# A change to a kernel

A Trainium2 kernel in raw Bass. Each change is traced through the code before it is run; then its result is given, and at the end why.

## The inputs

From the reference program:

~~~python
D_MODEL = 1024
BATCH = 1
SEQ = 1024
DEPTH = 1
CHUNK = 64
RNN_WIDTH = 1024
RNN_HEADS = 8
RNN_HEAD_DIM = RNN_WIDTH // RNN_HEADS
CONV_WIDTH = 4
LRU_C = 8.0
SGU_WIDTH = 1024
SGU_GROUPS = 8
SGU_GROUP_DIM = SGU_WIDTH // SGU_GROUPS
SGU_BLOCK = 2 * CHUNK
D_FF = 3 * D_MODEL
FFN_CONV_WIDTH = 3
N_BRANCHES = 2
N_MOD = 6
EPS = 1e-6
IN_COLS = 2 * RNN_WIDTH + 2 * SGU_WIDTH + N_BRANCHES * D_MODEL
kernel_name = "hybrid_rglru_sgu_convffn_block"
_drawn_inputs = setup_inputs
def setup_inputs(seed: int = 0) -> dict:
    key = jax.random.key(seed)
    ks = jax.random.split(key, 26)
    def nrm(k, shape, scale):
        return jax.random.normal(k, shape, jnp.float32) * scale
    a_c = jax.random.uniform(ks[12], (DEPTH, RNN_WIDTH), jnp.float32, 0.9, 0.999)
    s = a_c ** (1.0 / LRU_C)
    lru_lambda = jnp.log(s) - jnp.log1p(-s)
    return {
        "x": nrm(ks[0], (BATCH, SEQ, D_MODEL), 1.0),
        "c": nrm(ks[1], (BATCH, D_MODEL), 1.0),
        "w_ada": nrm(ks[2], (DEPTH, D_MODEL, N_MOD * D_MODEL), D_MODEL ** -0.5),
        "b_ada": nrm(ks[3], (DEPTH, N_MOD * D_MODEL), 0.02),
        "norm_mix_g": 1.0 + nrm(ks[4], (DEPTH, D_MODEL), 0.05),
        "w_in": nrm(ks[5], (DEPTH, D_MODEL, IN_COLS), D_MODEL ** -0.5),
        "rnn_conv_w": nrm(ks[6], (DEPTH, CONV_WIDTH, RNN_WIDTH), CONV_WIDTH ** -0.5),
        "rnn_conv_b": nrm(ks[7], (DEPTH, RNN_WIDTH), 0.02),
        "lru_w_a": nrm(ks[8], (DEPTH, RNN_HEADS, RNN_HEAD_DIM, RNN_HEAD_DIM), RNN_HEAD_DIM ** -0.5),
        "lru_b_a": nrm(ks[9], (DEPTH, RNN_WIDTH), 0.02),
        "lru_w_x": nrm(ks[10], (DEPTH, RNN_HEADS, RNN_HEAD_DIM, RNN_HEAD_DIM), RNN_HEAD_DIM ** -0.5),
        "lru_b_x": nrm(ks[11], (DEPTH, RNN_WIDTH), 0.02),
        "lru_lambda": lru_lambda,
        "sgu_ln_g": 1.0 + nrm(ks[13], (DEPTH, SGU_WIDTH), 0.05),
        "sgu_ln_b": nrm(ks[14], (DEPTH, SGU_WIDTH), 0.02),
        "sgu_w_s": nrm(ks[15], (DEPTH, SGU_GROUPS, SGU_BLOCK, SGU_BLOCK), SGU_BLOCK ** -0.5),
        "sgu_b_s": 1.0 + nrm(ks[16], (DEPTH, SGU_GROUPS, SGU_BLOCK), 0.1),
        "w_branch_a": nrm(ks[17], (DEPTH, RNN_WIDTH, D_MODEL), RNN_WIDTH ** -0.5),
        "w_branch_b": nrm(ks[18], (DEPTH, SGU_WIDTH, D_MODEL), SGU_WIDTH ** -0.5),
        "w_out": nrm(ks[19], (DEPTH, D_MODEL, D_MODEL), D_MODEL ** -0.5),
        "norm_ffn_g": 1.0 + nrm(ks[20], (DEPTH, D_MODEL), 0.05),
        "w_up": nrm(ks[21], (DEPTH, D_MODEL, 2 * D_FF), D_MODEL ** -0.5),
        "ffn_conv_w": nrm(ks[22], (DEPTH, FFN_CONV_WIDTH, 2 * D_FF), FFN_CONV_WIDTH ** -0.5),
        "ffn_conv_b": nrm(ks[23], (DEPTH, 2 * D_FF), 0.02),
        "w_down": nrm(ks[24], (DEPTH, D_FF, D_MODEL), D_FF ** -0.5),
        "norm_final_g": 1.0 + nrm(ks[25], (D_MODEL,), 0.05),
    }
def setup_inputs(seed=0):
    import zlib
    import numpy as np
    out = dict(_drawn_inputs(seed))
    spreads = {}
    factors = {'lru_b_a': 38.301,
     'lru_b_x': 8.0,
     'sgu_ln_g': 6.996,
     'sgu_ln_b': 28.588,
     'ffn_conv_b': 6.072,
     'rnn_conv_b': 3.577,
     'sgu_b_s': 3.564,
     'norm_ffn_g': 2.725}
    for name, (base, spread) in spreads.items():
        noise = np.random.default_rng([zlib.crc32(name.encode()), seed]).standard_normal(out[name].shape)
        drawn = base * np.exp(spread * noise) if base else spread * noise
        out[name] = __import__('jax').numpy.asarray(drawn.astype(out[name].dtype))
    for name, factor in factors.items():
        out[name] = (out[name] * factor).astype(out[name].dtype)
    return out
~~~

## The kernel

This version passes the check below. Parts that the changes do not touch are left out, as marked.

~~~python
from contextlib import ExitStack
import concourse.bass as bass
from concourse import mybir
F32 = mybir.dt.float32
F32R = mybir.dt.float32r
ALU = mybir.AluOpType
ACT = mybir.ActivationFunctionType
AX = mybir.AxisListType.X
P = 128
HALF = 512
EPS = 1e-6
LRU_C = 8.0
def build(nc, a, out):
    _, S, D = a["x"].shape
    KT = D // P
    NB = S // P
    G = a["sgu_w_s"].shape[1]
# ... lines 18 to 31 left out
    for t, rows in enumerate(ROWS):
        at = 0
# ... lines 34 to 47 left out
    w_in, w_ada, w_up, w_down = (tiles_of(x) for x in ("w_in", "w_ada", "w_up", "w_down"))
# ... lines 49 to 54 left out
    with ExitStack() as ctx:
        def sem(name):
            return ctx.enter_context(nc.semaphore(name))
        BASE = (nc.sbuf_base + 31) // 32 * 32
        KB = 1024
        TILE = 4 * S
        OFF = {}
        at = BASE
# ... lines 63 to 68 left out
        def place(name, shape, dt, region, offset=0):
            return nc.alloc_sbuf_tensor_at(name, [P] + shape, dt, offset=OFF[region] + offset)
        QUAD = 8 * HALF * 4
        KH = KT // 2
# ... lines 73 to 101 left out
        gg = [place(f"gg{i}", [S], F32, "X", (4 + i) * TILE) for i in range(2)]
        th, m2 = (place(n, [S], F32, "X", (6 + i) * TILE) for i, n in enumerate(("th", "m2")))
        la_a = place("la_a", [S], F32, "H", 3 * QUAD)
        ti = [place(f"ti{i}", [S], F32, "H", 3 * QUAD + (1 + i) * TILE) for i in range(2)]
        bd_raw = place("bd_raw", [2, P], F32, "BD")
        bd_split = place("bd_split", [2, 2, P], F32R, "BD", 2 * P * 4)
# ... lines 108 to 114 stand in the diff
        ya_split = place("ya_split", [KT, 2, S], F32R, "H")
        ya_raw = [place("ya_raw0", [KH, S], F32, "H", 3 * QUAD), place("ya_raw1", [KH, S], F32, "Y")]
        yb_split = [place(f"yb_split{k}", [2, S], F32R, "Y", ((1 + k // 2) % 4) * QUAD + k % 2 * 2 * TILE) for k in range(KT)]
        merged_split = place("merged_split", [KT, 2, S], F32R, "H")
        xT = place("xT", [KT, S], F32, "X")
        mt = place("mt", [S], F32, "T", 3 * TILE)
        to1q, to2q, to3q, to4q = (quad(f"to{i + 1}q", "Y", at * QUAD) for i, at in enumerate((1, 2, 3, 0)))
# ... lines 122 to 130 stand in the diff
        hidw = [place(f"hidw{i}", [2, S], F32, r, o) for i, (r, o) in enumerate(HID_AT)]
        part_b = [place(f"part_b{i}", [2, HALF], F32R, r, o) for i, (r, o) in enumerate(HID_AT)]
        part_t = [place(f"part_t{i}", [2, HALF], F32R, r, o) for i, (r, o) in enumerate(HID_AT)]
        raw_t = [place(f"raw_t{i}", [2, HALF], F32, r, o) for i, (r, o) in enumerate(HID_AT)]
        part_3 = [place(f"part_3{i}", [2, HALF], F32R, r, o + TILE) for i, (r, o) in enumerate(HID_AT)]
# ... lines 136 to 159 left out
        ident = const("ident", [P])
        ones = const("ones", [P])
        mod = const("mod", [6 * KT])
# ... lines 163 to 165 left out
        cact = const("cact", [KT])
# ... lines 167 to 181 left out
        def C(name, i=0, n=1):
            c0 = col[name] + i
            return pc[:, c0:c0 + n]
        XSLOT = (1, 2, 3)
        SCALE_PARTS = (0, 2)
        PE_ROWS = ((0, 1, 2, 4), (3, 4, 5), (), ())
        COPIER = (1, 1, 0, 1, 1, 1, 1, 1)
        ps = [ctx.enter_context(nc.psum_tensor(f"ps{i}", [P, 2, HALF], F32)) for i in range(4)]
        def flat(t):
            return t[:, :, :].rearrange("p h t -> p (h t)")
        def blocks(t):
            return t[:, :, :].rearrange("p h (b t) -> p (h b) t", t=P)
        consts_made, eps_made, param_T, param_col = sem("consts_made"), sem("eps_made"), sem("param_T"), sem("param_col")
        x_landed = [sem(f"x_landed{i}") for i in range(4)]
        rows_landed = [sem(f"rows_landed{i}") for i in range(2)]
        ada_landed = [[sem(f"ada_landed{p}_{i}") for i in range(2)] for p in range(4)]
        xT_psum, xT_copied = sem("xT_psum"), [sem("xT_copied_act"), sem("xT_copied_dve")]
        x_squared, x_root, x_diag, x_rbc = sem("x_squared"), sem("x_root"), sem("x_diag"), sem("x_rbc")
        vch, silu_t, cact_ready, lam_e, lru_consts = (sem(x) for x in ("vector_step", "silu_t", "cact_ready", "lam_e", "lru_consts"))
        rbc_kept, acc_ready, row_sum, row_ready, cols_ready, s1_ready, shift_ready = (
            sem(x) for x in ("rbc_kept", "acc_ready", "row_sum", "row_ready", "cols_ready", "s1_ready", "shift_ready"))
        tn_ready, norm_hi, norm_lo, spilled = sem("tn_ready"), sem("norm_hi"), sem("norm_lo"), sem("spilled")
        u_made, sum_hi, sum_lo = sem("u_made"), sem("sum_hi"), sem("sum_lo")
        f_hi, f_lo, used = sem("f_hi"), sem("f_lo"), sem("used")
        raw_land = [sem(f"raw_land{i}") for i in range(6)]
        s_made, snapped, joined = sem("s_made"), sem("snapped"), sem("joined")
        bd_landed, bd_hi, bd_lo, bd_done = (sem(x) for x in ("bd_landed", "bd_hi", "bd_lo", "bd_done"))
        tap0, conv_done, xc_hi, xc_lo = (sem(x) for x in ("tap0", "conv_done", "xc_hi", "xc_lo"))
        gelu_done, gates_read, ach, th_ready, w1_ready = (sem(x) for x in ("gelu_done", "gates_read", "scalar_step", "th_ready", "w1_ready"))
        m2_ready, msq_ready, tail_step, scanned, y_ready = (sem(x) for x in ("m2_ready", "msq_ready", "tail_step", "scanned", "y_ready"))
        ya_spilled = [sem(f"ya_spilled{i}") for i in range(2)]
# ... lines 213 to 225 stand in the diff
        x2_half, sq2_half, q2_half = sem("x2_half"), sem("sq2_half"), sem("q2_half")
        half_done = sem("half_done")
        ss_ready, ss_root, diag_ready, rbc_ready, nt_ready = (
            sem(x) for x in ("ss_ready", "ss_root", "diag_ready", "rbc_ready", "nt_ready"))
        dsh_ready, t_made = sem("dsh_ready"), sem("t_made")
        tap0ab, taps_done = sem("tap0ab"), sem("taps_done")
        ga_ready, g_ready, hid_hi, hid_lo = (sem(x) for x in ("ga_ready", "g_ready", "hid_hi", "hid_lo"))
        part_raw, part_hi, part_lo = sem("part_raw"), sem("part_hi"), sem("part_lo")
        part_out = [sem(f"part_{n}_out") for n in ("b", "t", "3")]
        block_landed = [sem(f"block_landed{i}") for i in range(7)]
        tile_done, down_used, fin_ready, sqf_ready, qf_added = (
            sem(x) for x in ("tile_done", "down_used", "fin_ready", "sqf_ready", "qf_added"))
        o_psum, o_act, o_dve, stored = (sem(x) for x in ("o_psum", "o_act", "o_dve", "stored"))
        H = [slice(h * HALF, (h + 1) * HALF) for h in range(2)]
        HB = NB // 2
        SEQ = [("G", 0), ("G", 1)] + [("R", m) for m in range(KT)] + [("ZV", i) for i in range(4)]
# ... lines 242 to 250 left out
        SEQ += [("M", 0)] + [("D", (KT // 2) * c + i) for c in range(len(CHUNKS)) for i in range(KT // 2)] + [("L", 0)]
        PLAIN = 2
        LATE = (PLAIN + 1, PLAIN + 3)
        ND = KT + KT * len(CHUNKS)
        assert CHUNKS[-1][1] == NP
# ... lines 256 to 263 stand in the diff
            return t // 2 + KH * (t % 2)
        def left_of(item):
            if item[0] in "ML":
                return [f"D{i}" for i in range(4)]
            if item in (("U", 0), ("B", 3)):
# ... lines 269 to 278 left out
        for item in SEQ:
            first_op[item] = n_ops
            names, own, loads[item] = left_of(item), {}, []
            for name in ("A11", "A21", "A22", "A12") if len(names) == 7 else names:
                slot, freed_by = spare.pop(0)
# ... lines 284 to 286 left out
            if len(names) == 7:
                slot, freed_by = spare.pop(0)
# ... lines 289 to 320 left out
            return part_raw, 4 * j + ("t1", "t2", "t3", "t4").index(part) + 1
        def part_landed(j, part):
# ... lines 323 to 331 stand in the diff
            kind, u = SEQ[pos]
            if kind == "G":
                return tg_ready, 2 * u + tile + 1
            if kind == "R":
                return (gelu_done if tile else conv_done), u + 1
            if kind in ("ZV", "ZU", "A", "B"):
                return {"ZV": zv_ready, "ZU": zu_ready, "A": ma_done, "B": mb_done}[kind], 2 * u + tile + 1
            if kind == "O":
                return x2_ready, 2 * u + tile + 1
            if kind == "M":
                return down_used, KT - 1 + tile
            if kind == "D":
                return down_used, KT + 2 * u + tile + 1
            return taps_done, 2 * u + tile + 1
# ... lines 346 to 349 left out
        ya_keep = nc.dram_tensor("ya_keep", (P, KT, S), F32, kind="Internal").ap()
# ... lines 351 to 354 left out
        def _(sp):
            def cols(w, c):
                return w[:, :, c:c + P]
            def load_rows(t):
                for name, n in ROWS[t]:
                    c0 = col[name] - t * P
# ... lines 361 to 363 left out
            def load_modulation(p):
                c0 = (D if p in SCALE_PARTS else 0) + p // 2 * HALF
                for i, k in enumerate((slice(0, KH), slice(KH, KT))):
                    sp.dma_start(ada_w[p][:, k, :], w_ada[:, k, c0:c0 + HALF]).then_inc(ada_landed[p][i], 16)
            def weights(pos, start=0, stop=4):
                kind, u = item = SEQ[pos]
                for name, slot, freed_by in loads[item][start:stop]:
                    if freed_by is not None:
                        sp.wait_ge(f_lo, freed_by + 1)
                    if kind in "ML":
                        i = int(name[1])
                        src = w_down[:, 2 * NP + (2 if kind == "L" else 0) + i % 2, i // 2 * HALF:(i // 2 + 1) * HALF]
                        dst = raw[slot][:, :, :].rearrange("p k c -> p (k c)")
                    elif kind == "D":
                        (k0, k1), m = CHUNKS[u // (KT // 2)], 2 * (u % (KT // 2)) + int(name[1]) - 1
                        src = w_down.rearrange("p (k t) c -> p t k c", t=2)[:, int(name[2]) - 1, k0:k1, m * P:(m + 1) * P]
                        dst = raw[slot][:, 0:k1 - k0, :]
                    else:
                        row, half = int(name[1]) - 1, int(name[2]) - 1
                        w, c0 = {"R": (w_in, row * D + u * P), "ZU": (w_in, 2 * D + (2 * u + row) * P),
                                 "ZV": (w_in, 3 * D + (2 * u + row) * P), "G": (w_in, 4 * D + (2 * (u if u > 1 else name[0] == "B") + row) * P),
                                 "A": (w_pa, (u + KH * row) * P), "B": (w_pb, (u + KH * row) * P),
                                 "O": (w_o, (2 * u + row) * P), "U": (w_up, (u + row * FT) * P)}[kind]
                        src, dst = w[:, KH * half:KH * half + KH, c0:c0 + P], raw[slot][:, :, :]
                    sp.dma_start(dst, src).then_inc(raw_land[slot], 16)
# ... lines 389 to 397 left out
            def gate_back(i):
                for s in range(2):
                    if i == 0:
                        sp.wait_ge(yb_ready, KT)
                        sp.wait_ge(tg_spilled[s], 16 * (7 if s else 9))
                    else:
# ... lines 404 to 419 stand in the diff
            load_x(2)
            load_x(3)
# ... lines 422 to 427 left out
            weights(0, 3, 4)
            load_modulation(3)
            weights(1)
            for e in range(2):
                sp.wait_ge(xT_copied[e], COPIER.count(e))
            sp.dma_start(x_keep[:, :, :], x0T[:, :, :]).then_inc(spilled, 16)
# ... lines 434 to 440 stand in the diff
                if pos > 2:
# ... lines 442 to 457 stand in the diff
                m = prev_unit(now, "R", 2)
                if m is not None:
                    sp.wait_ge(y_ready, m + 1)
                    sp.dma_start(ya_keep[:, m, :], ti[m % 2][:, :]).then_inc(ya_spilled[m % 2], 16)
                if SEQ[now] == ("R", KT - 1):
                    sp.wait_ge(tg_spilled[0], 48)
                    sp.dma_start(ws_raw[:, :, :], w_s).then_inc(ws_landed, 16)
                if SEQ[now] == ("ZV", 1):
                    sp.wait_ge(ya_spilled[0], 16 * KT // 2)
# ... lines 467 to 477 stand in the diff
                if SEQ[now] == ("O", 0):
                    sp.wait_ge(spilled, 16)
                    sp.wait_ge(mg_lo, KT)
                    for i, (ks, part) in enumerate(((slice(0, 2), "t3"), (slice(2, KH), "t3_last"), (slice(KH, KT), "t4_last"))):
                        sp.wait_ge(sum_lo, IN_LO + O_ORDER.index(part) + 1)
                        sp.dma_start(xT[:, ks, :], x_keep[:, ks, :]).then_inc(x_landed[i], 16)
# ... lines 484 to 541 left out
        def _(pool):
# ... lines 543 to 547 left out
            def weight_sums(item, parts=(0, 1)):
                n0, at = first_op[item], s_slots[item]
# ... lines 550 to 593 left out
        def _(pe):
            PRODUCTS = ((0, 0), (0, 1), (1, 0))
            def token_sums(psum, h, q=q):
                for j in range(HB):
                    last = nc.tensor.matmul(psum[:, j:j + 1], q[:, h * HALF + j * P:h * HALF + (j + 1) * P],
# ... lines 599 to 611 left out
            for i in range(NB):
# ... lines 613 to 616 left out
                for m in range(KT):
                    last = nc.tensor.transpose(blocks(ps[XSLOT[i % 3]])[:, m, :], xtok[:, i, m * P:(m + 1) * P], ident[:, :])
# ... lines 619 to 623 left out
            for t in range(1, len(ROWS)):
                last = param_columns(t)
            last.then_inc(param_T, 1)
            pe.wait_ge(cact_ready, 1)
            def column_sums(acc, n, psum):
                for j in range(n):
                    last = nc.tensor.matmul(psum[:, j:j + 1], acc[:, j * P:(j + 1) * P], ones[:, 0:1], start=True, stop=True)
                return last
            ROW_IN = (ps[3], ps[2])
            COLS = ps[3][:, 1, :]
# ... lines 634 to 644 left out
            def row_to_columns(p):
                pe.wait_ge(row_ready, p + 1)
                for j in range(KH):
                    last = nc.tensor.matmul(COLS[:, KH * p + j:KH * p + j + 1], mod_row[0:1, j * P:(j + 1) * P], ones[0:1, 0:1],
# ... lines 649 to 672 left out
            def set_free(pos, tile):
                if pos < 2:
                    return
                pe.wait_ge(*outputs_read(pos - 2, tile))
                now = pos - 1
# ... lines 678 to 680 left out
                if b is not None:
                    pe.wait_ge(mixed_ready if tile else vhat_ready, b + 1)
                if tile == 0 and SEQ[now] == ("ZV", 1):
                    pe.wait_ge(ws_ready, 1)
# ... lines 685 to 691 stand in the diff
                                            start=(first and w == 0 and x == 0), stop=(last and w == 1),
                                            skip_group_check=onto)
                return done
            def product7(bank, n, right, onto=False, row_ready=None):
# ... lines 696 to 791 left out
            def block_diag(m, banks):
# ... lines 793 to 795 left out
                for j in range(2):
                    for w, x in PRODUCTS:
                        for h in range(2):
                            last = nc.tensor.matmul(banks[j][:, h, :], bd_split[:, w, j, :], xc_split[:, x, H[h]],
                                                    start=(w == 0 and x == 0), stop=(w == 1))
                    last.then_inc(bd_done, 1)
            def between(pos, w):
                past = BANKS[(pos - 1) % 2]
# ... lines 804 to 806 left out
                if SEQ[pos] == ("ZV", 1) and w == 2:
                    pe.wait_ge(*outputs_read(pos - 1, 0))
                    pe.wait_ge(ws_masked, 1)
                    for g in range(G):
                        last = nc.tensor.transpose(blocks(past[0])[:, g, :], ws_raw[:, g, :], ident[:, :])
                    last.then_inc(ws_psum, 1)
                if SEQ[pos] == ("ZV", 2) and w == 2:
                    pe.wait_ge(*outputs_read(pos - 1, 0))
                    pe.wait_ge(ws_ready, 1)
                    for h in range(2):
# ... lines 817 to 829 stand in the diff
                        pe.wait_ge(vhat_ready, b + 1)
                        pe.wait_ge(sbias_ready, 1)
                        for g in range(G):
                            last = nc.tensor.matmul(blocks(past[1])[:, g, :], vhat[:, g, :], wsT[:, g, :], start=True, stop=True)
                        last.then_inc(mix_psum, 1)
            first_gates()
            for pos in range(2, AT["A", 0]):
                unit(pos, 0 if pos == 2 else None, between)
            def branch_free(pos):
                def free(s):
                    set_free(pos, s)
# ... lines 841 to 848 stand in the diff
            def branch_b(k, x, h):
                return yb_split[k][:, x, H[h]]
# ... lines 851 to 969 left out
            def middle_down(m, pos):
                n0 = first_op["M", 0]
                bank = BANKS[pos % 2][m % 2]
# ... lines 973 to 1015 left out
            def out_block(i):
# ... lines 1017 to 1027 left out
                for m in range(KT):
                    if i % HB == 0:
                        pe.wait_ge(fin_ready, KT * (i // HB) + m + 1)
                    last = nc.tensor.transpose(blocks(psum)[:, m, :], fin[:, m, i * P:(i + 1) * P], ident[:, :])
# ... lines 1032 to 1050 left out
        def _(act):
            epsc = eps_t[:, 0:1]
            def hi(n):
                slot, landed, count = slot_of[n]
# ... lines 1055 to 1225 left out
            def v_gelu(pos, s):
# ... lines 1227 to 1230 left out
                elif m < 4:
                    act.wait_ge(w1_ready, KT)
                else:
# ... lines 1234 to 1245 stand in the diff
            def u_gelu(pos, s):
                m = 2 * SEQ[pos][1] + s
# ... lines 1248 to 1250 left out
                else:
                    act.wait_ge(yb_ready, m - 1)
                nc.scalar.activation(tg[s][:, :], flat(BANKS[pos % 2][s]), ACT.Gelu_apprx_tanh).then_inc(zu_ready, 1)
            def ya_high(k):
                act.wait_ge(kept_back[k // KH], 16)
                if k < 6:
                    act.wait_ge(*used_at[first_op["ZU", 3] + (1, 2, 4)[k // 2]])
                else:
                    act.wait_ge(ya_lo, KH)
                nc.scalar.activation(ya_split[:, k, 0, :], ya_raw[k // KH][:, k % KH, :], ACT.Copy).then_inc(ya_hi, 1)
            def yb_high(k):
                act.wait_ge(yb_ready, k + 1)
# ... lines 1263 to 1276 left out
            for pos in range(2, AT["A", 0]):
# ... lines 1278 to 1281 left out
                for w in range(7):
# ... lines 1283 to 1286 left out
                    if w == 0:
                        if SEQ[pos] == ("ZV", 1):
                            snap(pos, 0)
                        if m is not None:
# ... lines 1291 to 1298 stand in the diff
                        if pos == 2:
                            u_high(2)
                        if b is not None:
                            deviation(b)
                        if SEQ[pos] == ("ZU", 3):
                            ya_high(0)
                            ya_high(1)
# ... lines 1306 to 1313 stand in the diff
                        if SEQ[pos] == ("ZV", 1):
                            act.wait_ge(ws_psum, 1)
                            nc.scalar.activation(wsT[:, :, :], blocks(BANKS[(pos - 1) % 2][0]), ACT.Copy).then_inc(ws_ready, 1)
                    if w == 5:
                        if SEQ[pos] == ("ZU", 3):
# ... lines 1319 to 1329 left out
                    if m is not None and w == 6:
                        hi(n0 + 9)
                    if w == 6 and kind != "R":
                        OUT[kind](pos, 0)
# ... lines 1334 to 1342 stand in the diff
                n0 = first_op[kind, i]
                for w in range(4):
                    if SEQ[pos] == ("A", 0):
# ... lines 1346 to 1448 left out
            def tap(u, s, pos):
                n0, slot = first_op["U", u], hid_slot(u)
# ... lines 1451 to 1467 left out
            def hid_high(u):
                slot = hid_slot(u)
# ... lines 1470 to 1604 left out
        def _(dve):
# ... lines 1606 to 1665 left out
            def mod_pieces(p, ks):
                acc, mine = part_acc[p], [k for k in range(KT) if k not in PE_ROWS[p]]
# ... lines 1668 to 1677 left out
            def mod_columns(p):
                dve.wait_ge(cols_ready, p + 1)
                c0 = (KT if p in SCALE_PARTS else 0) + p // 2 * KH
                return V.tensor_tensor(mod[:, c0:c0 + KH], ps[3][:, 1, KH * p:KH * p + KH], C("b_ada", c0, KH), ALU.add)
# ... lines 1682 to 1707 left out
            def u_low(i):
# ... lines 1709 to 1715 left out
                else:
                    for k in range(KH):
                        bias = mod[:, KH + k:KH + k + 1] if i == 1 else dsh1[:, k:k + 1]
                        dve.wait_ge(sum_hi, (KH + 1) * (i - 1) + k + 2)
                        last = V.scalar_tensor_tensor(dst[:, 1, k, :], src[:, k, :], bias, dst[:, 0, k, :].bitcast(F32),
# ... lines 1721 to 1802 left out
                dve.wait_ge(w1_ready, m + 1)
                V.tensor_tensor(ti[m % 2][:, :], ti[m % 2][:, :], m2[:, :], ALU.mult).then_inc(tail_step, 1)
# ... lines 1805 to 1810 stand in the diff
                step(V.bn_stats(stats[:, 1, :], bank[:, 1, :]))
                V.bn_aggr(mv[:, :], stats[:, :, :].rearrange("p a b -> p (a b)")).then_inc(var_ready, 1)
            def v_norm(b, bank):
                dve.wait_ge(sd_ready, b + 1)
                step(V.reciprocal(rsd[:, :], sd[:, :]))
                V.tensor_scalar(vhat[:, :, :], blocks(bank), mv[:, 0:1], rsd[:, 0:1], ALU.subtract, ALU.mult)\
                 .then_inc(vhat_ready, 1)
            def mix_out(b, bank):
                dve.wait_ge(mix_psum, b + 1)
                step(V.tensor_tensor(blocks(bank), blocks(bank),
                                     pc[:, col["sgu_ln_g"]:col["sgu_ln_g"] + G].unsqueeze(2).to_broadcast([P, G, P]), ALU.mult))
                V.tensor_tensor(vv[:, :, b * P:(b + 1) * P], blocks(bank), sbias[:, :, :], ALU.add).then_inc(mixed_ready, 1)
            def mix_bias(bank):
                dve.wait_ge(r_psum, 1)
                dve.wait_ge(ws_landed, 32)
                for g in range(G):
                    last = V.scalar_tensor_tensor(sbias[:, g, :], blocks(bank)[:, g, :], C("sgu_ln_b", g), sbias[:, g, :],
# ... lines 1828 to 1841 left out
            for pos in range(2, AT["A", 0]):
# ... lines 1843 to 1846 left out
                past = BANKS[(pos - 1) % 2]
                for w in range(7):
# ... lines 1849 to 1882 left out
                    if item == ("ZU", 1) and w == 6:
                        yb_mul(0)
                        yb_mul(1)
                    if item in (("ZU", 2), ("ZU", 3)) and w < 2:
                        yb_mul(2 * item[1] - 2 + w)
# ... lines 1888 to 1912 stand in the diff
                m = row_of(t)
                dve.wait_ge(*branch_end("A", t))
                dve.wait_ge(tg_back[t % 2], 16 * (t // 2 + 1))
                dve.wait_ge(yb_lo, m + 1)
                V.scalar_tensor_tensor(xT[:, m, :], tg[t % 2][:, :], 1.0, flat(BANKS[AT["A", t // 2] % 2][t % 2]),
                                       ALU.add, ALU.mult).then_inc(ma_done, 1)
            def gate_b(t):
                m = row_of(t)
                dve.wait_ge(*branch_end("B", t))
# ... lines 1922 to 1924 left out
                step(V.scalar_tensor_tensor(mt[:, :], tg[t % 2][:, :], 1.0, flat(BANKS[AT["B", t // 2] % 2][t % 2]),
                                            ALU.add, ALU.mult))
# ... lines 1927 to 1944 left out
            for pos in range(AT["A", 0], AT["B", 3]):
# ... lines 1946 to 1948 left out
                for w in range(4):
# ... lines 1950 to 1960 left out
                    if SEQ[pos] == ("A", 0):
                        for k in ((0, 1), (2, 3, 4), (5, 6, 7), ())[w]:
                            yb_low(k)
                    if w == 2 and pos in SUMS_AT:
# ... lines 1965 to 1972 stand in the diff
                        ada_piece(3, 2 * w + 1)
                    if w == 2 and not (kind == "B" and i):
                        gate(2 * i)
                    if kind == "B" and i and w == 0:
# ... lines 1977 to 1983 left out
            def proj_sums(i, part):
                n0, at = first_op["O", i], s_slots["O", i]
                made = 4 * block_unit["O", i]
                a11, a21, a22, a12, s1 = (raw[at[x][0]][:, :, :] for x in ("A11", "A21", "A22", "A12", "S1"))
                if part == 0:
                    dve.wait_ge(f_lo, at["S1"][1] + 1)
# ... lines 1990 to 2082 left out
            def first_proj(pos, n0):
# ... lines 2084 to 2089 left out
                merged_sum(xT[:, KT - 1, H[0]], xT[:, KT - 1, H[0]], to2_last[:, :])
                to_low("t4")
                join(pos, 0)
# ... lines 2093 to 2099 stand in the diff
                proj_sums(1, 0)
                proj_sums(1, 1)
                lo(n0 + 8)
# ... lines 2103 to 2205 left out
            def hid_low(u):
                slot = hid_slot(u)
# ... lines 2208 to 2413 left out
~~~

## The check

Each version is built for the chip and then run in the instruction-level simulator with its race detector on. The run must end, and the outputs must be finite and agree with the reference within bounds. A version can fail by a data race, a semaphore race, a deadlock, NaN or inf, wrong values, a read of memory that it has not written, or a refusal by the build. The simulator fills memory that was never written with NaN and refuses most reads of bytes that still belong to an earlier tile.

## Change 1, to the kernel above

~~~diff
--- before.py
+++ after.py
@@ -108,7 +108,6 @@
         vv = place("vv", [KT, S], F32, "X")
         tg = [place(f"tg{i}", [S], F32, "T", (1 + i) * TILE) for i in range(2)]
         ws_raw = place("ws_raw", [G, P], F32, "T", 1 * TILE)
-        vstage = place("vstage", [G, P], F32, "H", 3 * QUAD)
         sbias = place("sbias", [G, P], F32, "H", 3 * QUAD + TILE)
         vhat = place("vhat", [G, P], F32, "H", 3 * QUAD + 2 * TILE)
         wsT = place("wsT", [G, P], F32, "H", 3 * QUAD + 3 * TILE)
@@ -122,9 +121,11 @@
         to2_last = place("to2_last", [HALF], F32, "T", 3 * TILE)
         snap_o1, snap_o5 = (place(n, [HALF], F32, "T", TILE + i * 4 * HALF) for i, n in enumerate(("snap_o1", "snap_o5")))
         sq_o = place("sq_o", [S], F32, "T", 2 * TILE)
-        ada_ring = [[place("ada_ring0", [D], F32, "X", 6 * TILE), place("ada_ring1", [D], F32, "T", 3 * TILE)],
-                    [place(f"ada_ring{2 + i}", [D], F32, "H", 3 * QUAD + at * TILE) for i, at in enumerate((0, 1, 3))]]
-        ada_acc = [place("ada_acc0", [D], F32, "X", 7 * TILE), place("ada_acc1", [D], F32, "H", 3 * QUAD + 2 * TILE)]
+        ada_ring = [place(f"ada_ring{i}", [D], F32, "H", 3 * QUAD + at * TILE) for i, at in enumerate((0, 1, 3))]
+        ada_acc = place("ada_acc", [D], F32, "H", 3 * QUAD + 2 * TILE)
+        QC = 2 * P
+        quarter_ring = [place(f"quarter_ring{i}", [QC], F32, "H", 3 * QUAD + i * 4 * QC) for i in range(4)]
+        quarter_acc = place("quarter_acc", [QC], F32, "BD", 2 * KB)
         n22, n12 = (place(n, [KH, HALF], F32, "H", (i + 1) * QUAD) for i, n in enumerate(("n22", "n12")))
         HID_AT = [("H", 3 * QUAD), ("H", 3 * QUAD + QUAD // 2), ("T", TILE), ("H", 0)]
         hid = [place(f"hid{i}", [2, S], F32R, r, o) for i, (r, o) in enumerate(HID_AT)]
@@ -213,13 +214,13 @@
         tg_ready, tg_spilled, tg_back = sem("tg_ready"), [sem(f"tg_spilled{i}") for i in range(2)], [sem(f"tg_back{i}") for i in range(2)]
         zv_ready, ws_landed, ws_masked, ws_psum, ws_ready = (sem(x) for x in ("zv_ready", "ws_landed", "ws_masked", "ws_psum", "ws_ready"))
         r_psum, sbias_ready = sem("r_psum"), sem("sbias_ready")
-        staged, v_psum, var_ready, sd_ready, vhat_ready, mix_psum, mixed_ready, zu_ready, yb_ready = (
-            sem(x) for x in ("staged", "v_psum", "var_ready", "sd_ready", "vhat_ready", "mix_psum", "mixed_ready",
+        v_psum, var_ready, sd_ready, vhat_ready, mix_psum, mixed_ready, zu_ready, yb_ready = (
+            sem(x) for x in ("v_psum", "var_ready", "sd_ready", "vhat_ready", "mix_psum", "mixed_ready",
                              "zu_ready", "yb_ready"))
         kept_back, ya_hi, ya_lo = [sem(f"kept_back{i}") for i in range(2)], sem("ya_hi"), sem("ya_lo")
         yb_hi, yb_lo, ma_done, mb_done, mg_hi, mg_lo = (
             sem(x) for x in ("yb_hi", "yb_lo", "ma_done", "mb_done", "mg_hi", "mg_lo"))
-        ring_landed, ring_used = [sem(f"ring_landed{s}") for s in range(3)], sem("ring_used")
+        ring_landed, ring_used = [sem(f"ring_landed{s}") for s in range(4)], sem("ring_used")
         ada_sum, ada_psum, mod_ready = (
             sem(x) for x in ("ada_sum", "ada_psum", "mod_ready"))
         x2_ready, sq2_ready, q2_added = (sem(x) for x in ("x2_ready", "sq2_ready", "q2_added"))
@@ -256,8 +257,12 @@
         AT = {item: pos for pos, item in enumerate(SEQ)}
         BANKS = [(ps[2], ps[1]), (ps[0], ps[3])]
         V_BLOCK = {AT["G", 2 + b] if b < 6 else AT["ZU", b - 6]: b for b in range(NB)}
-        ADA_AT = {AT["A", 1]: 0, AT["A", 2]: 1, AT["B", 0]: 2, AT["B", 1]: 3}
-        SUMS_AT = {AT["A", 2]: 0, AT["A", 3]: 1, AT["B", 1]: 2, AT["B", 3]: 3}
+        ADA_AT = {AT["B", 0]: 2, AT["B", 1]: 3}
+        SUMS_AT = {AT["B", 1]: 2, AT["B", 3]: 3}
+        QUARTER_AT = {pos: V_BLOCK[pos] for pos in V_BLOCK}
+        QUARTERS = 2 * D // QC
+        EARLY = KT * QUARTERS
+        assert QUARTERS == len(QUARTER_AT)
         def plain(item):
             return item[0] in "ABML" or item in (("G", 0), ("O", 3)) or item[0] == "U" and item[1] < PLAIN
         def row_of(t):
@@ -323,9 +328,10 @@
             kind, n = PLACE_OF[part]
             return part_out[kind], 16 * (PER_PAIR[kind] * j + n)
         def ring_place(e, k):
-            n = KT * (e % 2) + k
-            slots = len(ada_ring[e // 2])
-            return n % slots, 16 * (n // slots + 1 + (KT if e >= 2 and n % slots < 2 else 0))
+            n = KT * (e - 2) + k
+            return n % len(ada_ring), 16 * (n // len(ada_ring) + 1 + EARLY // len(quarter_ring))
+        def quarter_used(j, k):
+            return ring_used, KT * j + k + 1
         def prev_unit(pos, kind, back=1):
             return SEQ[pos - back][1] if pos >= back and SEQ[pos - back][0] == kind else None
         def outputs_read(pos, tile):
@@ -404,16 +410,24 @@
                         sp.wait_ge(ma_done if i <= 4 else mb_done, 2 * (i - 1) % KT + s + 1)
                     sp.dma_start(tg[s][:, :], gate_keep[:, KT * (i // KH) + i % KH + KH * s, :]).then_inc(tg_back[s], 16)
             def ada_pieces(e, start, stop):
-                ring = ada_ring[e // 2]
                 for k in range(start, stop):
                     slot = ring_place(e, k)[0]
-                    if KT * (e % 2) + k >= len(ring):
-                        sp.wait_ge(ring_used, KT * e + k + 1 - len(ring))
-                    elif e == 0:
-                        sp.wait_ge(yb_lo, KT)
+                    n = KT * (e - 2) + k
+                    if n >= len(ada_ring):
+                        sp.wait_ge(ring_used, EARLY + n + 1 - len(ada_ring))
                     else:
                         sp.wait_ge(*used_at[first_op["B", 0] - 1])
-                    sp.dma_start(ring[slot][:, :], w_ada[:, k, (e + 2) * D:(e + 3) * D]).then_inc(ring_landed[slot], 16)
+                    sp.dma_start(ada_ring[slot][:, :], w_ada[:, k, (e + 2) * D:(e + 3) * D]).then_inc(ring_landed[slot], 16)
+            def quarter_pieces(j, *ks):
+                for k in ks:
+                    n = KT * j + k
+                    if n == 0:
+                        sp.wait_ge(scanned, KT)
+                    if n >= len(quarter_ring):
+                        sp.wait_ge(ring_used, n + 2 - len(quarter_ring))
+                    slot = n % len(quarter_ring)
+                    sp.dma_start(quarter_ring[slot][:, :], w_ada[:, k, 2 * D + j * QC:2 * D + (j + 1) * QC])\
+                      .then_inc(ring_landed[slot], 16)
             load_x(0)
             load_x(1)
             load_rows(0)
@@ -434,7 +448,18 @@
             load_block_diag(0)
             for pos in range(2, NF):
                 now = pos - 1
-                weights(pos, 0, 4 if pos == 2 else 2)
+                weights(pos, 0, 1)
+                if now - 1 in QUARTER_AT:
+                    quarter_pieces(QUARTER_AT[now - 1], 7)
+                if SEQ[now - 1] == ("ZU", 1):
+                    sp.wait_ge(mixed_ready, NB)
+                    sp.wait_ge(ring_used, EARLY)
+                    sp.wait_ge(ya_spilled[0], 16 * KT // 2)
+                    sp.wait_ge(ya_spilled[1], 16 * KT // 2)
+                    sp.dma_start(ya_raw[0][:, :, :], ya_keep[:, 0:KH, :]).then_inc(kept_back[0], 16)
+                if now in QUARTER_AT:
+                    quarter_pieces(QUARTER_AT[now], 0, 1, 2)
+                weights(pos, 1, 4 if pos == 2 else 2)
                 g = prev_unit(now, "G")
                 if g is not None:
                     spill_gate(g, 0)
@@ -442,16 +467,20 @@
                     weights(pos, 2, 3)
                 if g is not None:
                     spill_gate(g, 1)
+                if now in QUARTER_AT:
+                    quarter_pieces(QUARTER_AT[now], 3)
                 if pos > 2:
                     weights(pos, 3, 4)
+                if now in QUARTER_AT:
+                    quarter_pieces(QUARTER_AT[now], 4, 5, 6)
                 if SEQ[now][0] in "AB":
                     gate_back(SEQ[now][1] + (4 if SEQ[now][0] == "B" else 0))
                 if now in ADA_AT:
-                    ada_pieces(ADA_AT[now], len(ada_ring[ADA_AT[now] // 2]), 7 if ADA_AT[now] == 3 else 8)
+                    ada_pieces(ADA_AT[now], len(ada_ring), 7 if ADA_AT[now] == 3 else 8)
                 if SEQ[now] == ("B", 2):
                     ada_pieces(3, 7, 8)
                 if pos in ADA_AT:
-                    ada_pieces(ADA_AT[pos], 0, len(ada_ring[ADA_AT[pos] // 2]))
+                    ada_pieces(ADA_AT[pos], 0, len(ada_ring))
                 m = prev_unit(now, "R")
                 if m is not None and m + 1 < KT:
                     load_block_diag(m + 1)
@@ -467,11 +496,6 @@
                     sp.wait_ge(ws_masked, 1)
                     sp.dma_start(sbias[:, :, :].rearrange("p g t -> p (g t)"), b_s.to_broadcast([P, G * P]))\
                       .then_inc(ws_landed, 16)
-                if SEQ[now] == ("ZU", 1):
-                    sp.wait_ge(mixed_ready, NB)
-                    sp.wait_ge(ya_spilled[0], 16 * KT // 2)
-                    sp.wait_ge(ya_spilled[1], 16 * KT // 2)
-                    sp.dma_start(ya_raw[0][:, :, :], ya_keep[:, 0:KH, :]).then_inc(kept_back[0], 16)
                 if SEQ[now] == ("ZU", 3):
                     sp.wait_ge(*used_at[first_op["ZU", 3]])
                     sp.dma_start(ya_raw[1][:, :, :], ya_keep[:, KH:KT, :]).then_inc(kept_back[1], 16)
@@ -685,7 +709,7 @@
                 if tile == 0 and SEQ[now] == ("ZV", 2):
                     pe.wait_ge(sbias_ready, 1)
                 if tile == 0 and e is not None:
-                    pe.wait_ge(mod_ready, e + 1)
+                    pe.wait_ge(mod_ready, QUARTERS + e - 1)
             def three(bank, left, lk, right, rk, first, last, onto=False):
                 for w, x in PRODUCTS:
                     done = nc.tensor.matmul(bank, left[:, w, lk, :], right[:, x, rk, :],
@@ -817,13 +841,22 @@
                         last = nc.tensor.matmul(past[0][:, h, :], ones[:, :],
                                                 wsT[:, 4 * h:4 * h + 4, :].rearrange("p g t -> p (g t)"), start=True, stop=True)
                     last.then_inc(r_psum, 1)
+                if pos - 1 in QUARTER_AT:
+                    j = QUARTER_AT[pos - 1]
+                    if w == 2:
+                        pe.wait_ge(*outputs_read(pos - 1, 1))
+                        pe.wait_ge(*quarter_used(j, KT - 1))
+                        column_sums(quarter_acc, QC // P, past[1][:, 0, 0:QC // P]).then_inc(ada_psum, 1)
+                    if w == 4:
+                        pe.wait_ge(mod_ready, j + 1)
                 if pos in V_BLOCK:
                     b = V_BLOCK[pos]
                     if w == 1:
                         pe.wait_ge(*outputs_read(pos - 1, 0))
-                        pe.wait_ge(staged, b + 1)
+                        if b == 0:
+                            pe.wait_ge(zv_ready, KT)
                         for g in range(G):
-                            last = nc.tensor.transpose(blocks(past[0])[:, g, :], vstage[:, g, :], ident[:, :])
+                            last = nc.tensor.transpose(blocks(past[0])[:, g, :], vv[:, g, b * P:(b + 1) * P], ident[:, :])
                         last.then_inc(v_psum, 1)
                     if w == 4:
                         pe.wait_ge(*outputs_read(pos - 1, 1))
@@ -841,8 +874,8 @@
                     if s == 1 and pos in SUMS_AT:
                         e = SUMS_AT[pos]
                         pe.wait_ge(*outputs_read(pos - 1, 0))
-                        pe.wait_ge(ada_sum, e + 1)
-                        column_sums(ada_acc[e // 2], KT, BANKS[(pos - 1) % 2][0][:, 0, 0:KT]).then_inc(ada_psum, 1)
+                        pe.wait_ge(ada_sum, e - 1)
+                        column_sums(ada_acc, KT, BANKS[(pos - 1) % 2][0][:, 0, 0:KT]).then_inc(ada_psum, 1)
                 return free
             def branch_a(k, x, h):
                 return ya_split[:, k, x, H[h]]
@@ -1234,12 +1267,6 @@
                     act.wait_ge(y_ready, KT)
                     act.wait_ge(tail_step, KT)
                 nc.scalar.activation(vv[:, m, :], flat(BANKS[pos % 2][s]), ACT.Gelu_apprx_tanh).then_inc(zv_ready, 1)
-            def stage(b):
-                if b == 0:
-                    act.wait_ge(zv_ready, KT)
-                else:
-                    act.wait_ge(v_psum, b)
-                nc.scalar.activation(vstage[:, :, :], vv[:, :, b * P:(b + 1) * P], ACT.Copy).then_inc(staged, 1)
             def deviation(b):
                 act.wait_ge(var_ready, b + 1)
                 nc.scalar.activation(sd[:, :], mv[:, 1:2], ACT.Sqrt, bias=epsc).then_inc(sd_ready, 1)
@@ -1291,8 +1318,6 @@
                             block_diag_high(m)
                         elif pos > 2:
                             OUT[SEQ[pos - 1][0]](pos - 1, 1)
-                        if SEQ[pos] == ("G", 2):
-                            stage(0)
                     if w == 1 and m is not None:
                         gate_gelu(pos - 1)
                     if w == 2:
@@ -1306,8 +1331,6 @@
                     if w == 3:
                         if pos == 2:
                             gate_tanh(1, 1)
-                        if b is not None and b + 1 < NB:
-                            stage(b + 1)
                         if SEQ[pos] == ("ZU", 3):
                             ya_high(2)
                             ya_high(3)
@@ -1334,9 +1357,9 @@
             def merged_high(t):
                 act.wait_ge(mb_done, t + 1)
                 if row_of(t) == KT - 2:
-                    act.wait_ge(ring_used, 4 * KT)
+                    act.wait_ge(ring_used, EARLY + 2 * KT)
                 if row_of(t) == KT - 1:
-                    act.wait_ge(mod_ready, 4)
+                    act.wait_ge(mod_ready, QUARTERS + 2)
                 nc.scalar.activation(merged_split[:, row_of(t), 0, :], xT[:, row_of(t), :], ACT.Copy).then_inc(mg_hi, 1)
             for pos in range(AT["A", 0], AT["B", 3]):
                 kind, i = SEQ[pos]
@@ -1805,6 +1828,25 @@
             def scan(m):
                 dve.wait_ge(tail_step, m + 1)
                 V.tensor_tensor_scan(ti[m % 2][:, :], la_a[:, :], ti[m % 2][:, :], 0.0, ALU.mult, ALU.add).then_inc(scanned, 1)
+            FIRST_OPS = ((), (0,), (1, 2), (3,), (4,), (5,), (6, 7))
+            QUARTER_OPS = ((0,), (1, 2), (3,), (4,), (5,), (6,), (7,))
+            def quarter_piece(j, k):
+                n = KT * j + k
+                w, before = quarter_ring[n % len(quarter_ring)], quarter_ring[(n - 1) % len(quarter_ring)]
+                dve.wait_ge(ring_landed[n % len(quarter_ring)], 16 * (n // len(quarter_ring) + 1))
+                if k == 0:
+                    V.tensor_scalar(w[:, :], w[:, :], cact[:, 0:1], None, ALU.mult).then_inc(ring_used, 1)
+                else:
+                    dve.wait_ge(*quarter_used(j, k - 1))
+                    if k == KT - 1 and j:
+                        dve.wait_ge(ada_psum, j)
+                    dst = quarter_acc if k == KT - 1 else w
+                    V.scalar_tensor_tensor(dst[:, :], w[:, :], cact[:, k:k + 1], before[:, :], ALU.mult, ALU.add)\
+                     .then_inc(ring_used, 1)
+            def quarter_columns(j, bank):
+                n, c0 = QC // P, 2 * KT + QC // P * j
+                dve.wait_ge(ada_psum, j + 1)
+                V.tensor_tensor(mod[:, c0:c0 + n], bank[:, 0, 0:n], C("b_ada", c0, n), ALU.add).then_inc(mod_ready, 1)
             def v_stats(b, bank):
                 dve.wait_ge(v_psum, b + 1)
                 V.bn_stats(stats[:, 0, :], bank[:, 0, :])
@@ -1888,25 +1930,30 @@
                     if item == ("ZU", 3):
                         for k in ((), (), (), (0, 1), (2, 3), (), (4, 5))[w]:
                             ya_low(k)
+                    if pos - 1 in QUARTER_AT and w == 3:
+                        quarter_columns(QUARTER_AT[pos - 1], past[1])
                     if w or m is None:
                         lo(n0 + w + 3)
+                    if pos in QUARTER_AT:
+                        for k in (QUARTER_OPS if QUARTER_AT[pos] else FIRST_OPS)[w]:
+                            quarter_piece(QUARTER_AT[pos], k)
             def ada_piece(e, k):
                 slot, landed = ring_place(e, k)
-                acc, w = ada_acc[e // 2], ada_ring[e // 2][slot]
+                acc, w, used_before = ada_acc, ada_ring[slot], EARLY + KT * (e - 2) + k
                 dve.wait_ge(ring_landed[slot], landed)
                 if k == 0:
-                    if e:
-                        dve.wait_ge(ada_psum, e)
+                    if e > 2:
+                        dve.wait_ge(ada_psum, QUARTERS + e - 2)
                     V.tensor_scalar(acc[:, :], w[:, :], cact[:, 0:1], None, ALU.mult).then_inc(ring_used, 1)
                 else:
-                    dve.wait_ge(ring_used, KT * e + k)
+                    dve.wait_ge(ring_used, used_before)
                     V.scalar_tensor_tensor(acc[:, :], w[:, :], cact[:, k:k + 1], acc[:, :], ALU.mult, ALU.add)\
                      .then_inc(ring_used, 1)
                 if k == KT - 1:
-                    dve.wait_ge(ring_used, KT * e + KT)
+                    dve.wait_ge(ring_used, used_before + 1)
                     dve.sem_inc(ada_sum, 1)
             def mod_part(e, bank):
-                dve.wait_ge(ada_psum, e + 1)
+                dve.wait_ge(ada_psum, QUARTERS + e - 1)
                 V.tensor_tensor(mod[:, (e + 2) * KT:(e + 3) * KT], bank[:, 0, 0:KT], C("b_ada", (e + 2) * KT, KT), ALU.add)\
                  .then_inc(mod_ready, 1)
             def gate_a(t):
@@ -1965,8 +2012,7 @@
                         mod_part(SUMS_AT[pos], BANKS[(pos - 1) % 2][0])
                     if pos in ADA_AT:
                         e = ADA_AT[pos]
-                        late = 2 if e == 3 else 4
-                        for k in range(late * (w - 2), late * (w - 1)) if e % 2 and w >= 2 else range(2 * w, 2 * w + 2) if e % 2 == 0 else ():
+                        for k in range(2 * (w - 2), 2 * (w - 1)) if e % 2 and w >= 2 else range(2 * w, 2 * w + 2) if e % 2 == 0 else ():
                             ada_piece(e, k)
                     if SEQ[pos] == ("B", 2) and w >= 2:
                         ada_piece(3, 2 * w)
@@ -2093,7 +2139,7 @@
                 join(pos, 1)
                 lo(n0 + 6)
                 to_low("t4_last")
-                dve.wait_ge(mod_ready, 4)
+                dve.wait_ge(mod_ready, QUARTERS + 2)
                 V.tensor_scalar(g1h[:, :], mod[:, 2 * KT:3 * KT], 0.5, None, ALU.mult)
                 step(modulation(s2, 4, "norm_ffn_g"))
                 lo(n0 + 7)
~~~

### Trace

1. Hunks in order.
- `vstage` and the semaphore `staged` go; `ring_landed` grows to 4.
- `ada_ring` becomes three tiles at H+3·QUAD, tiles 0, 1, 3; `ada_acc` is tile 2. New: `quarter_ring`, four [256] fp32 slots in tile 0, and `quarter_acc` at BD+2 KiB.
- `ADA_AT` and `SUMS_AT` keep e = 2, 3. `QUARTER_AT` = `V_BLOCK`, QUARTERS = 8, EARLY = 64.
- `ring_place` gets a new base; `quarter_used` is new.
- SP: `quarter_pieces`, a reordered loop, the `ya_raw[0]` load moved.
- PE: `mod_ready` and `ada_sum` counts, quarter column sums into `past[1]`, transposes straight from `vv`.
- ACT: `stage` is removed, counts change.
- DVE: `quarter_piece`, `quarter_columns`, recounted `ada_piece` and `mod_part`.

2. Ring counts. Piece n = 8j+k lands in slot n%4, and DVE waits `16 * (n // 4 + 1)`: 16 for n=0, 32 for n=5, 256 for n=63. After the quarter pieces each of the four semaphores stands at 256. `ring_place` adds `EARLY // len(quarter_ring)` = 16, so ada piece n=0 waits 16·17 = 272, the next DMA on slot 0. Slot n%4 is last read by piece n−3 as `before`; its increment brings `ring_used` to n−2, and SP waits `n + 2 - 4` = n−2. For n=4 the wait is 2, which piece 1 (reader of slot 0) gives. Each semaphore has one DMA in flight, because the next DMA on a slot follows the consumption of the last one.

3. Later counts. `ring_used` reaches 64 after the quarters and 80 after e=3; ACT waits `EARLY + 2 * KT` = 80. `ada_psum` is 8, then 9 (e=2), then 10 (e=3); `mod_part` waits `QUARTERS + e - 1` = 9, 10; `ada_piece(3, 0)` waits 9 before it overwrites `ada_acc`. `ada_sum` waits e−1 = 1, 2. `mod_ready` waits 9, 10, and 10 at both final readers. All agree with the increments. With `late` = 2, e=3 runs k=0..3 at B1; the calls at B2 add 4..7.

4. Values. Quarter j loads columns `2*D + 256j` and gives two `mod` columns at c0 = 16+2j: 16..31, the range that e = 0, 1 filled. Running sum: w ← w·c_k + before, with k=7 into `quarter_acc`. `DVE wait_ge(*quarter_used(j, k - 1))` orders the same-engine read.

5. Who last used the ring bytes? Tile 0 of H+3·QUAD is `la_a`, read by `tensor_tensor_scan`; `sp.wait_ge(scanned, KT)` at n=0 closes that. `ya_raw[0]` covers all four tiles and now waits `ring_used` ≥ 64 and `mixed_ready` ≥ 8. `mix_out(7)` follows the last reads of `vhat`, `wsT` and `sbias`, so the overwrite is ordered.

6. `quarter_acc`. `bd_raw` holds bytes 0–1023 of BD, `bd_split` 1024–3071, `quarter_acc` 2048–3071, inside `bd_split`. The last block-diagonal matmuls precede scan 7, and the first write of `quarter_acc` follows a DMA that waited on `scanned` ≥ 8. `dve.wait_ge(ada_psum, j)` keeps piece (j,7) behind PE's read of quarter j−1. Legality: these bytes are also named as an F32R tensor that matmuls read, and an F32 write now lands on them. The Trainium skill does not say how the build treats that; the write uses a separate F32 name and no F32R read follows it.

7. Transposes from `vv`. `vv[:, g, b*P:(b+1)*P]` is a contiguous [128,128] fp32 SBUF operand. `pe.wait_ge(zv_ready, KT)` at b=0 covers all eight writes. `mix_out(b)` overwrites block b only after `mix_psum` ≥ b+1, which needs `vhat_ready`, `sd_ready`, `var_ready` and `v_psum` ≥ b+1, so the transposes of block b are complete. Blocks b+1 onward are other columns. The `v_psum` wait removed with `stage` guarded `vstage` only; its `zv_ready` wait guarded the read of `vv` and now stands on PE; `deviation` keeps its own.

8. PSUM bank 0 of `past[1]`, columns 0:2. PE writes at w==2 after `outputs_read(pos - 1, 1)`. DVE reads in `quarter_columns` after `ada_psum` ≥ j+1. PE waits `mod_ready` ≥ j+1 at w==4, before the mixing matmuls overwrite `past[1]`; those matmuls use start=True and do not accumulate, so the cleared bits cost nothing. For j=7 (pos = ZU2) no mixing follows, and the same wait precedes the reuse of the bank in ZU3. For j ≥ 1, `past[1]` at pos was the mixing bank two positions earlier, and unit pos−1 refilled it only after `mixed_ready` in `set_free`. No other engine touches that bank in between in the printed lines.

9. Can SP block in a cycle? Positions: G0=0, G1=1, R=2..9, ZV=10..13; the V blocks start at G2. On the trip now=P with quarter j, the order is `weights(P+1,0,1)`, (j−1,7), (j,0..2), `weights(1,2)`, `weights(2,3)`, (j,3), `weights(3,4)`, (j,4..6). DVE at P runs `lo(n0+w+3)` and then the pieces: k=0 at w0, k=1,2 at w1, k=3 at w2, k=7 at w6.
 - (j,0) needs `ring_used` 8j−2, piece (j−1,5), at w4 of P−1. (j,1) needs (j−1,6) at w5. (j,2) needs (j−1,7) at w6 of P−1. (j−1,7) is issued first and needs (j−1,4) at w3.
 - (j,3) needs (j,1) at w1 of P; (j,4..6) need (j,1..3)+1, that is pieces done by w2–w3.
 - Correction to the last line: n=8j+3 waits 8j+1, piece (j,0); (j,4), (j,5), (j,6) wait on pieces (j,1), (j,2), (j,3), done by w2.
 Every piece wait looks back to an earlier piece whose DMA is already issued.

10. Do the interleaved weight loads close a cycle? `weights` waits `f_lo` ≥ freed_by+1. DVE runs three operands ahead: `lo(n0+w+3)` at w4, w5, w6 of P handles the first three operands of P+1. `weights(P+1,0,1)` stands before piece (j−1,7), which DVE needs at w6 of P−1, after `lo(n0+9)` of P−1, which is operand 2 of P. So its slot must be freed by an operand no later than operand 2 of P. `weights(P+1,1,3)` stands before (j,3), needed at w2 after operand 5 of P, and after (j,0..2). `weights(3,4)` stands before (j,4), needed after operand 6 of P at w3. The lines that fix `freed_by` and the operand order are left out, so these three bounds cannot be evaluated. In the other direction, operand 0 of P+1 is needed at w4 of P, and its DMA is issued ahead of all pieces of j; the second load follows (j,2), which only needs position P−1.

11. PE side. PE at w2 of P waits piece (j−1,7), done at w6 of P−1, and DVE at w3 waits for that column sum. DVE's w0–w2 work at P depends on PE through `v_psum` at w1, which is earlier. Piece (j,7) needs `ada_psum` ≥ j, given at w2 of P. No cycle arises. For j=0, `FIRST_OPS` delays the pieces by one slot; SP issues (0,7) on the next trip after one `weights` call and `ring_used` ≥ 5, which piece 4 gives at w4.

12. The moved `ya_raw[0]` load now sits on trip now=ZU2, after piece (7,7) is issued, and waits for `ring_used` 64, given at w6 of ZU1. It delays `weights(ZU3,1,..)`, first needed at w5 of ZU2. `ya_high(0)` at ZU3 waits `kept_back[0]`, which arrives.

13. Weighing. No fault shows in the printed lines: counts, slots and overwrites close. The open risks are the weight-slot bounds of step 10 (deadlock) and the F32 write over `bd_split` (build). The riskiest new access is the column sum into `past[1][:, 0, 0:2]`, closed by `pe.wait_ge(mod_ready, j + 1)`. The version is expected to pass.

Verdict before the run: it passes the check (chance of passing: 66 in 100).

### Result

The version passed the check. It also gave the right result on a Trainium2 chip.

## Why change 1 passed

A near version deadlocked:

~~~text
DeadlockException: Deadlock detected!
simulate(): machine quiescent with 13 timeline(s) still parked — deadlock:
  Core 0: SP waits for DVE, DVE waits for SP.
  Core 0: SP is stuck at I-624 (EventSemaphore, just before kernel.py:498): ring_used (Sem210) is 63 and must be >= 64. DVE I-15087 (TensorScalarPtr, kernel.py:1844) would add 1, but comes 1 instruction after I-15086, where DVE is stuck; 16 more instructions would add to it.
  Core 0: DVE is stuck at I-15086 (EventSemaphore, just before kernel.py:1844): ring_landed3 (Sem209) is 240 and must be >= 256. SP I-629 (DMACopy, kernel.py:429) would add 16, but comes 3 instructions after I-624, where SP is stuck.
[cut]
~~~

From that version to this one:

~~~diff
--- before.py
+++ after.py
@@ -452,4 +452,10 @@
                 if now - 1 in QUARTER_AT:
                     quarter_pieces(QUARTER_AT[now - 1], 7)
+                if SEQ[now - 1] == ("ZU", 1):
+                    sp.wait_ge(mixed_ready, NB)
+                    sp.wait_ge(ring_used, EARLY)
+                    sp.wait_ge(ya_spilled[0], 16 * KT // 2)
+                    sp.wait_ge(ya_spilled[1], 16 * KT // 2)
+                    sp.dma_start(ya_raw[0][:, :, :], ya_keep[:, 0:KH, :]).then_inc(kept_back[0], 16)
                 if now in QUARTER_AT:
                     quarter_pieces(QUARTER_AT[now], 0, 1, 2)
@@ -491,10 +497,4 @@
                     sp.dma_start(sbias[:, :, :].rearrange("p g t -> p (g t)"), b_s.to_broadcast([P, G * P]))\
                       .then_inc(ws_landed, 16)
-                if SEQ[now] == ("ZU", 1):
-                    sp.wait_ge(mixed_ready, NB)
-                    sp.wait_ge(ring_used, EARLY)
-                    sp.wait_ge(ya_spilled[0], 16 * KT // 2)
-                    sp.wait_ge(ya_spilled[1], 16 * KT // 2)
-                    sp.dma_start(ya_raw[0][:, :, :], ya_keep[:, 0:KH, :]).then_inc(kept_back[0], 16)
                 if SEQ[now] == ("ZU", 3):
                     sp.wait_ge(*used_at[first_op["ZU", 3]])
~~~

The rule comes from the code and the message confirms it: an engine's wait must come after every DMA that the awaited count depends on, when the same engine issues that DMA.

The load into `ya_raw[0]` overwrites the bytes of `quarter_ring`, so it needs `sp.wait_ge(ring_used, EARLY)`, which is 64. The 64th increment comes from piece n = 8·7+7 = 63, in slot 3, which DVE starts only at `ring_landed[3]` = 16·16 = 256. SP issues the last piece of a quarter one trip late, through `if now - 1 in QUARTER_AT: quarter_pieces(QUARTER_AT[now - 1], 7)`. For quarter 7 at ("ZU", 1), that is the trip where `SEQ[now - 1] == ("ZU", 1)`. The passing version puts the wait on that trip, directly after the issue.

The near version kept the block under `if SEQ[now] == ("ZU", 1)`, one trip earlier. There only pieces 0 to 62 are issued. `ring_used` stops at 63, and slot 3 has 15 landings, 240. The message gives exactly these values: SP at I-624 needs 64, DVE at I-15086 needs 256, and the DMA I-629 that would add 16 stands behind SP's wait. The `mixed_ready` and `ya_spilled` waits are the same in both versions.

The trace in hindsight. Step 12 decided it: it placed the `ya_raw[0]` load "after piece (7,7) is issued" with the wait for 64, the ordering whose absence deadlocked the near version. Step 9's slip "(j,3) needs (j,1)" was corrected on the spot to 8j+1, piece (j,0); two other statements are too wide, neither with any effect on the verdict. Step 2's "last read by piece n−3 as `before`" fails for n = 8j+3, where that piece has k = 0 and reads no `before`; the last reader is then piece n−4 itself, and the wait for n−2 still covers it. Step 11's delay by one slot holds for pieces 0 to 6 only, since `FIRST_OPS` keeps piece 7 at w6. Step 10 left three weight-slot bounds unevaluated because `freed_by` is not printed, and step 6 left open the F32 write over `bd_split`. The run ended and the build accepted the kernel, which settles both, and the chip gave the right result. Steps 3, 6 and 8 rested partly on left-out lines (the `e` of `set_free`, the wait of `block_diag`, other users of `past[1]`).

To carry over. When a queue gets a wait on a ring's final consumer count, find the trip on which that same queue issues the ring's last DMA and check that the wait stands after it, above all where the last piece is deferred to the next trip.
